# A change to a kernel

A Trainium2 kernel in raw Bass. Each change is traced through the code before it is run; then its result is given, and at the end why.

## The inputs

From the reference program:

~~~python
D_MODEL = 1024
BATCH = 1
SEQ = 1024
DEPTH = 1
DEC_BATCH = 8
DEC_SEQ = 8
PAST_LEN = 8192
PAGE_SIZE = 128
GDN_HEADS = 4
GDN_DK = 128
GDN_DV = 128
CONV_W = 4
GDN_CHUNK = 64
MLA_HEADS = 4
Q_LORA = 256
KV_LORA = 256
QK_NOPE = 128
QK_ROPE = 64
V_DIM = 128
ROPE_THETA = 10000.0
QBLK = 128
N_EXPERTS = 64
TOP_K = 8
N_GROUPS = 8
TOPK_GROUPS = 4
D_EXPERT = 256
D_SHARED = 256
ROUTED_SCALE = 2.5
EXPERT_BLOCK = 128
PLE_DIM = 256
EPS = 1e-6
GDN_QK_W = GDN_HEADS * GDN_DK
GDN_V_W = GDN_HEADS * GDN_DV
CONV_CH = 2 * GDN_QK_W + GDN_V_W
MLA_V_W = MLA_HEADS * V_DIM
MIX_WIDTH = GDN_V_W + MLA_V_W
MLA_Q_W = MLA_HEADS * (QK_NOPE + QK_ROPE)
MLA_SCALE = (QK_NOPE + QK_ROPE) ** -0.5
IN_SIZES = (CONV_CH, GDN_V_W, GDN_HEADS, GDN_HEADS, Q_LORA, KV_LORA, QK_ROPE)
IN_SPLITS = [int(s) for s in np.cumsum(IN_SIZES)[:-1]]
IN_WIDTH = int(sum(IN_SIZES))
kernel_name = 'hybrid_gdn_mla_moe_ple_step'
~~~

The reference program's inputs, by name, type and shape:

~~~text
x_prompt: float32 [1, 1024, 1024]
x_sample: float32 [8, 8, 1024]
p_prompt: float32 [1, 1, 1024, 256]
p_sample: float32 [1, 8, 8, 256]
cache_ckv: float32 [1, 640, 128, 256]
cache_krope: float32 [1, 640, 128, 64]
state_gdn: float32 [1, 8, 4, 128, 128]
state_conv: float32 [1, 8, 3, 1536]
page_table: int32 [8, 64]
g_mix: float32 [1, 1024]
w_in: float32 [1, 1024, 2632]
gdn_conv_w: float32 [1, 4, 1536]
gdn_a_log: float32 [1, 4]
gdn_dt_bias: float32 [1, 4]
gdn_norm: float32 [1, 128]
mla_g_q: float32 [1, 256]
mla_w_uq: float32 [1, 256, 768]
mla_g_kv: float32 [1, 256]
mla_w_uk: float32 [1, 256, 4, 128]
mla_w_uv: float32 [1, 256, 4, 128]
w_out: float32 [1, 1024, 1024]
g_ffn: float32 [1, 1024]
w_router: float32 [1, 1024, 64]
router_bias: float32 [1, 64]
w_exp_gate: float32 [1, 64, 1024, 256]
w_exp_up: float32 [1, 64, 1024, 256]
w_exp_down: float32 [1, 64, 256, 1024]
w_sh_gate: float32 [1, 1024, 256]
w_sh_up: float32 [1, 1024, 256]
w_sh_down: float32 [1, 256, 1024]
g_ple: float32 [1, 1024]
w_ple_gate: float32 [1, 1024, 1024]
w_ple_proj: float32 [1, 256, 1024]
g_final: float32 [1024]
~~~

## The kernel

This version passes the check below. Parts that the changes do not touch are left out, as marked.

~~~python
from collections import namedtuple
from contextlib import ExitStack
import numpy as np
import concourse.bass as bass
from concourse import mybir
F32 = mybir.dt.float32
I32 = mybir.dt.int32
ALU = mybir.AluOpType
ACT = mybir.ActivationFunctionType
AX_X = mybir.AxisListType.X
P = 128
D = 1024
KD = D // P
TP = 8
NT = TP + 1
SB, ST = 8, 8
SR = SB * ST
H = 4
DK = 128
CC = 3 * H
R = 256
RO = 64
# ... lines 23 to 27 left out
MLA_SCALE = float(DK + RO) ** -0.5
# ... lines 29 to 37 left out
LV = 7
TAILS = (64, 0, 32, 0, 64, 0, 32, 32)
MAX_TAIL = 64
# ... lines 41 to 44 left out
    def sb(self, name, shape, dt=F32):
        return self.stack.enter_context(self.nc.sbuf_tensor(name, shape, dt))
# ... lines 47 to 51 left out
    def sem(self, name):
        self.taken.append(self.stack.enter_context(self.nc.semaphore(name)))
        return self.taken[-1]
# ... lines 55 to 81 left out
def phase_gdn(nc, d):
    with ExitStack() as st, Semaphores(nc) as s:
        c = Ctx(nc, st)
        W4 = [P, H, P]
        HALF = P // 2
# ... lines 87 to 92 left out
        ss = c.sb("p1_ss", [P, 1])
# ... lines 94 to 98 left out
        ident = c.sb("p2_ident", [P, P])
# ... lines 100 to 103 left out
        rows_b = c.sb("p2_rows_b", [P, SB])
        dt_bc = c.sb("p2_dt", [P, H])
        ea_bc = c.sb("p2_ea", [P, H])
        eps = c.sb("p2_eps", [P, 1])
# ... lines 108 to 131 left out
        kd = c.sb("p2_kd", [P, 2, H, P])
        QKT = c.sb("p2_QKT", [P, 2, H, P])
        gate = c.sb("p2_gate", [P, 2, H, P])
        LT = c.sb("p2_LT", W4)
        CT = c.sb("p2_CT", [P, 3, H, P])
        Wm = c.sb("p2_W", [P, 2, H, P])
        X = c.sb("p2_X", [P, 2, H, P])
        nwT = c.sb("p2_nwT", W4)
        vn = c.sb("p2_vn", W4)
        S = c.sb("p2_S", W4)
        o = c.sb("p2_o", W4)
        rno = c.sb("p2_rno", [P, H])
        o1 = c.sb("p2_o1", W4)
# ... lines 145 to 152 stand in the diff
        psW = c.ps("p2_psW", W4)
        psX = c.ps("p2_psX", [P, 2, H, HALF])
        psV = c.ps("p2_psV", W4)
        psQ = c.ps("p2_psQ", W4)
# ... lines 157 to 170 left out
        qkv_done = s.sem("p1_qkv_done")
        qkv_out = s.sem("p1_qkv_out")
        conv_done = s.sem("p1_conv_done")
        y_ready = s.sem("p1_y_ready")
# ... lines 175 to 178 left out
        state_in = s.sem("p2_state_in")
# ... lines 180 to 205 left out
        dve_T = s.sem("p2_dve_T")
# ... lines 207 to 228 left out
        s_state_pe = s.sem("p2_s_state_pe")
        s_state_dve = s.sem("p2_s_state_dve")
        s_state_kd = s.sem("p2_s_state_kd")
        STEPS = range(-2, TP + 2)
        def count(t):
# ... lines 234 to 239 stand in the diff
            return X[:, 0, h]
        def TT(h):
            return X[:, 1, h]
        def even(ap, l):
            return ap.rearrange("p (b two n) -> p b two n", two=2, n=1 << l)[:, :, 0]
# ... lines 245 to 250 left out
        with nc.Block() as block:
            @block.sync
            def _(sp):
                def load(p):
                    if p:
                        sp.wait_ge(u_ready, p)
                    sp.dma_start(xb[:], d["x"][p]).then_inc(x_in, 16)
# ... lines 258 to 265 left out
                sp.dma_start(ident[:], d["ident"]).then_inc(p_consts_in, 16)
# ... lines 267 to 278 left out
                for k in STEPS:
                    p = tile(k + 2)
                    if p is not None:
# ... lines 282 to 287 left out
                        if p == TP:
                            sp.wait_ge(tails_ready, 1)
                            sp.dma_start(d["conv_s"], sc[:]).then_inc(tails_stored, 16)
                            sp.wait_ge(qkv_done, 3 * NT)
                            sp.dma_start(Ss, d["state"]).then_inc(state_in, 16)
# ... lines 293 to 297 left out
                sp.wait_ge(s_state_dve, SB)
# ... lines 299 to 304 left out
            def _(pe):
                def heads(dst, lhs, rhs, **k):
                    for h in range(H):
                        i = pe.matmul(dst(h), lhs(h), rhs(h), **({"start": True, "stop": True} | k))
                    return i
# ... lines 310 to 317 left out
                def nat(p, n, first, last):
                    at, w = ((0, ZW), (ZW + LW, TW), (ZW, LW))[n]
                    bank = (psB, psA, psB)[n]
# ... lines 321 to 333 left out
                def qkv(p, m):
                    n = m // 4
                    bank = (psA, psB, psA)[n]
# ... lines 337 to 345 left out
                    if m % 4 == 3:
                        i.then_inc(qkv_done, 1)
                def raw(t):
                    pe.wait_ge(y_ready, t + 1)
# ... lines 350 to 365 left out
                def rows(t):
                    m = 1 if t == TP else 0
                    pe.wait_ge(dve_gc, t + 1)
                    heads(lambda h: psR[:, h], lambda h: gb[:, h], lambda h: tri2[:, m]).then_inc(pe_rows, 1)
# ... lines 370 to 381 left out
                def grams(t):
                    pe.wait_ge(dve_qkT, t + 1)
                    pe.wait_ge(act_kbT, t + 1)
                    heads(lambda h: psQ[:, h], lambda h: kT[:, h], lambda h: kbT[:, h])
                    heads(lambda h: psK[:, h], lambda h: kT[:, h], lambda h: qT[:, h]).then_inc(pe_grams, 1)
                def first(t):
                    pe.wait_ge(pool_C, done(t, 0))
                    heads(lambda h: psW[:, h], lambda h: CT[:, 0, h], lambda h: ident[:]).then_inc(pe_w, 1)
                def below(t, l):
                    if l >= count(t):
# ... lines 392 to 398 stand in the diff
                    if l >= count(t):
# ... lines 400 to 407 stand in the diff
                    pe.wait_ge(dve_TT, done(t, count(t) - 1))
                    pe.wait_ge(pool_kd, t + 1)
                    if t:
                        pe.wait_ge(dve_S, t)
                    heads(lambda h: psV[:, h], lambda h: kbg[:, t % 2, h], TT).then_inc(pe_wT, 1)
                def v_new(t):
                    pe.wait_ge(act_nwT, t + 1)
                    for h in range(H):
                        pe.matmul(psV[:, h], TT(h), vb[:, t % 2, h], start=True, stop=False)
                        i = pe.matmul(psV[:, h], nwT[:, h], S[:, h], start=False, stop=True)
                    i.then_inc(pe_v_new, 1)
                def out(t):
                    pe.wait_ge(act_vn, t + 1)
                    pe.wait_ge(dve_QKT, t + 1)
                    for h in range(H):
                        pe.matmul(psV[:, h], qgT[:, t % 2, h], S[:, h], start=True, stop=False)
                        i = pe.matmul(psV[:, h], QKT[:, t % 2, h], vn[:, h], start=False, stop=True)
                    i.then_inc(pe_out, 1)
                def state(t):
                    pe.wait_ge(act_o, t + 1)
                    heads(lambda h: psV[:, h], lambda h: kd[:, t % 2, h], lambda h: vn[:, h]).then_inc(pe_state, 1)
# ... lines 429 to 434 left out
                def sample_core(t):
                    def by_batch(n, bank, lhs, rhs, cols_of, done):
# ... lines 437 to 444 left out
                        for h in range(H):
                            i = pe.transpose(bank[:, h], vnT[:, h], ident[:])
                        i.then_inc(done, 1)
                    pe.wait_ge(state_in, 16)
                    pe.wait_ge(act_nwT, t + 1)
                    by_batch(0, psW, lambda h: vb[:, t % 2, h], TT, lambda h: nwT[:, h], pe_v_new)
                    pe.wait_ge(dve_vn, 1)
                    pe.wait_ge(dve_QKT, t + 1)
                    by_batch(1, psK, lambda h: vn[:, h], lambda h: QKT[:, t % 2, h], lambda h: qgT[:, t % 2, h], pe_out)
                    for b in range(SB):
# ... lines 455 to 461 stand in the diff
                    if k == -1:
                        pe.wait_ge(consts_in, 16 * 8)
# ... lines 464 to 470 left out
                    for l in range(1, LV):
# ... lines 472 to 511 left out
            def _(act):
                def norm(p):
# ... lines 514 to 518 left out
                    act.activation(ss[:], ss[:], ACT.Sqrt, bias=eps[:], scale=1.0 / D).then_inc(rs_ready, 1)
                def turned_u(p):
                    if p:
                        act.wait_ge(nat_done, 3 * p)
                    for a, bank in enumerate((psA, psB)):
                        act.wait_ge(u_turned, 2 * p + a + 1)
                        act.copy(uT[:, 4 * a:4 * a + 4].rearrange("p k n -> p (k n)"), bank[:]).then_inc(uT_ready, 1)
                def z_out(p):
# ... lines 527 to 529 left out
                    act.copy(zb[:, p % 2, 0:ZW], psB[:, 0:ZW]).then_inc(nat_out, 1)
                def rest_out(p):
# ... lines 532 to 534 left out
                    act.copy(zb[:, p % 2, ZW:ZW + 2 * H], psA[:, RO:RO + 2 * H]).then_inc(nat_out, 1)
                def latents_out(p):
                    act.wait_ge(nat_done, 3 * p + 3)
                    act.copy(lat[:, 0:LW], psB[:]).then_inc(nat_out, 1)
                def silu_y(p):
                    act.wait_ge(conv_done, 3 * p + 3)
                    act.activation(y[:], y[:], ACT.Silu).then_inc(y_ready, 1)
# ... lines 542 to 544 left out
                def gates(t):
# ... lines 546 to 549 left out
                    act.activation(t1[:], t1[:], ACT.Ln, bias=1.0).then_inc(act_softplus, 1)
# ... lines 551 to 568 left out
                def turned(t):
# ... lines 570 to 584 left out
                def out(t):
                    act.wait_ge(pe_out, t + 1)
                    if t:
                        act.wait_ge(dve_o_normed, t)
                    act.copy(o[:], (psK if t == TP else psV)[:]).then_inc(act_o, 1)
                    act.drain()
                    for h in range(H):
                        act.activation(o1[:, h], o[:, h], ACT.Square, accum_out=rno[:, h:h + 1])
# ... lines 593 to 652 left out
            def _(dve):
# ... lines 654 to 669 left out
                def conv(p, n):
                    bank = (psA, psB, psA)[n]
# ... lines 672 to 678 left out
                    dve.wait_ge(qkv_done, 3 * p + n + 1)
                    if p < TP:
                        dve.tensor_copy(qx[:, 4 * n:4 * n + 4, 3:P + 3],
                                        bank[:].rearrange("p (c n) -> p c n", c=4)).then_inc(qkv_out, 1)
                    else:
                        dve.tensor_copy(qs[:, 4 * n:4 * n + 4, :, 3:ST + 3], bank[:].rearrange("p (c n) -> p c n", c=4)[:, :, 0:SR]
                                        .rearrange("p c (b t) -> p c b t", b=SB)).then_inc(qkv_out, 1)
# ... lines 686 to 725 left out
                def normed(t):
# ... lines 727 to 732 left out
                    dve.tensor_tensor(qn[:], psQ[:], bc(rn[:, 0:H].unsqueeze(2), W4), ALU.mult).then_inc(dve_normed, 1)
# ... lines 734 to 739 left out
                def turned(t):
                    dve.wait_ge(pe_turned_qk, t + 1)
                    dve.tensor_copy(kT[:], psK[:])
                    dve.tensor_copy(qT[:], psQ[:]).then_inc(dve_qkT, 1)
# ... lines 744 to 749 left out
                def grams(t):
                    dve.drain()
                    if t:
                        dve.wait_ge(pool_C, done(t - 1, count(t - 1) - 1))
                    dve.wait_ge(pe_grams, t + 1)
                    dve.tensor_tensor(LT[:], psQ[:], dec[:], ALU.mult).then_inc(dve_LT, 1)
                    dve.tensor_tensor(QKT[:, t % 2], psK[:], dec[:], ALU.mult).then_inc(dve_QKT, 1)
                def level(t, l):
                    if l >= count(t):
                        return
                    if l == 0:
                        one = bc(ident[:].unsqueeze(1), W4)
                        dve.wait_ge(pe_w, done(t, 0))
                        dve.tensor_tensor(X[:, 0], one, psW[:], ALU.subtract).then_inc(dve_T, 1)
                        dve.tensor_tensor(X[:, 1], one, CT[:, 0], ALU.subtract).then_inc(dve_TT, 1)
                        return
# ... lines 766 to 771 stand in the diff
                def state(t):
                    dve.wait_ge(pe_state, t + 1)
                    for h in range(H):
                        i = dve.scalar_tensor_tensor(S[:, h], S[:, h], elast[:, t % 2, h:h + 1], psV[:, h],
                                                     ALU.mult, ALU.add)
                    i.then_inc(dve_S, 1)
                def tail_norm(t):
                    dve.wait_ge(act_o_root, t + 1)
                    dve.reciprocal(rno[:], rno[:])
# ... lines 781 to 786 left out
                    dve.tensor_tensor(o1[:], o1[:], gate[:, t % 2], ALU.mult).then_inc(dve_o_normed, 1)
                def sample_core(t):
                    for n, b in ((0, psW), (1, psK)):
                        dve.wait_ge(s_turned_in, n + 1)
                        dve.tensor_copy(vnT, b[:]).then_inc(s_turned_out, 1)
                        if n == 0:
                            dve.wait_ge(pe_v_new, t + 1)
                            dve.tensor_copy(vn[:], psW[:]).then_inc(dve_vn, 1)
                    for b in range(SB):
                        last = ST * (b + 1) - 1
                        dve.wait_ge(s_state_pe, b + 1)
# ... lines 798 to 808 left out
                for k in STEPS:
# ... lines 810 to 852 left out
                    if t == TP:
                        dve.wait_ge(state_in, 16)
# ... lines 855 to 860 left out
            def _(pool):
                def blocks(t, l):
                    if l >= count(t):
                        return
                    if l >= 3:
                        pool.wait_ge(pe_w, done(t, l - 3))
                    elif t:
                        pool.wait_ge(pe_w, done(t - 1, count(t - 1) - 1))
                    if l == 3:
                        pool.wait_ge(dve_TT, done(t, 0))
                    if l == 0 and t:
                        pool.wait_ge(dve_TT, done(t - 1, 0))
                    pool.tensor_tensor(CT[:, l % 3], LT[:], bc(levels[:, l:l + 1], W4), ALU.mult).then_inc(pool_C, 1)
                def zero(t, l):
# ... lines 875 to 878 left out
                    elif t:
                        pool.wait_ge(pe_x, copied(t - 1, count(t - 1) - 1))
                    pool.memset(Wm[:, l % 2], 0.0).then_inc(pool_zeroed, 1)
# ... lines 882 to 892 left out
                def rest(t):
# ... lines 894 to 897 left out
                    pool.tensor_tensor(kd[:, t % 2], kn[:], bc(ek[:].unsqueeze(2), W4), ALU.mult).then_inc(pool_kd, 1)
                pool.wait_ge(consts_in, 16 * 8)
                for k in STEPS:
                    t, f = tile(k), tile(k + 1)
                    if t is not None:
# ... lines 903 to 906 left out
                        for l in range(3, LV):
# ... lines 908 to 913 left out
                    if f is not None:
                        scaled_k(f)
# ... lines 916 to 928 stand in the diff
    G, J, PC = 2, 4, 4
    NC = NPAGE // PC
# ... lines 931 to 938 left out
    half = RO // 2
# ... lines 940 to 959 left out
    ck = Ctx(nc, kept)
    ident = d["sb_ident"] = ck.sb("kept_ident", [P, P])
# ... lines 962 to 964 left out
    with ExitStack() as st, Semaphores(nc) as s:
        c = Ctx(nc, st)
        early = c.sb("at_early", [P, 8960])
        prompt = c.sb("at_prompt", [P, 16896])
        small = c.sb("at_small", [P, 784])
        def part(area, at, *shape):
            n = int(np.prod(shape))
            ap = area[:, at:at + n]
            if len(shape) == 2:
                return ap.rearrange("p (a b) -> p a b", a=shape[0])
            if len(shape) == 4:
                return ap.rearrange("p (a b c e) -> p a b c e", a=shape[0], b=shape[1], c=shape[2])
            if len(shape) == 3:
                return ap.rearrange("p (a b c) -> p a b c", a=shape[0], b=shape[1])
            return ap
# ... lines 980 to 986 left out
        sq = part(early, 5440, 2, 2, R)
# ... lines 988 to 993 left out
        cT = part(early, 8448, 4, P)
        w_out = part(early, 0, KD, D)
        sg = part(early, 8192, DE)
        hs = part(early, 8448, DE)
        hT = part(early, 8704, 2, P)
        KN = part(prompt, 0, H, TP * P)
        KR = part(prompt, 4096, TP * P)[0:RO]
        QN = part(prompt, 5120, 2, H, P)
        QR = part(prompt, 6144, 2, H, P)[0:RO]
        V = part(prompt, 7168, TP, H * DK)
# ... lines 1004 to 1010 stand in the diff
        none = part(prompt, 13312, NQ, E, 2).bitcast(I32)
        pad = part(prompt, 16640, NQ, 2).bitcast(I32)
        oT = part(prompt, 0, 2, KD, P)
        x = part(prompt, 2048, 2, D)
        g_bc = part(prompt, 4096, D)
        hh = part(prompt, 5120, 2, D)
        w_sh = part(prompt, 7168, KD, 2 * DE)
        w_dn = part(prompt, 11264, 2, D)
        n2 = part(prompt, 13312, 2, D)
        nT = part(prompt, 15360, KD, P)
# ... lines 1021 to 1053 left out
        acc = c.sb("at_acc", [P, R])
        ols = c.sb("at_ols", [P, 2, P])
        s_om = c.sb("at_s_om", [P, H, P])
        bias = c.sb("at_bias", [P, E])
        before = c.sb("at_before", [P, P])
# ... lines 1059 to 1065 left out
        rs = part(small, 6, 2)
        eps = part(small, 8, 1)
        mc = part(small, 9, 1)
        den = part(small, 10, 1)
        ss = part(small, 11, 1)
# ... lines 1071 to 1093 left out
        psT = c.ps("at_psT", [P, TP, P])
# ... lines 1095 to 1105 left out
        tile_in = [s.sem(f"at_tile_in{u}") for u in range(2)]
        rooted = s.sem("at_rooted")
# ... lines 1108 to 1131 left out
        sc_qr = s.sem("at_sc_qr")
        sc_lat = s.sem("at_sc_lat")
        sc_qrT = s.sem("at_sc_qrT")
# ... lines 1135 to 1141 stand in the diff
        o_done = s.sem("at_o_done")
        o_out = s.sem("at_o_out")
# ... lines 1144 to 1172 left out
        h_ready = s.sem("mx_h_ready")
        m_rooted = s.sem("mx_rooted")
        n_ready = s.sem("mx_n_ready")
# ... lines 1176 to 1199 left out
        def at_slot(k, lag):
            return k - lag if 0 <= k - lag < N else None
# ... lines 1202 to 1220 left out
        with nc.Block() as block:
            @block.sync
            def _(sp):
# ... lines 1224 to 1268 left out
                def more_v(v):
                    back = chunk(at_unit(v, 1))
# ... lines 1271 to 1338 left out
            def _(pool):
# ... lines 1340 to 1348 left out
                def more_v(v):
                    back = chunk(at_unit(v, 1))
# ... lines 1351 to 1389 left out
            def _(pe):
# ... lines 1391 to 1397 left out
                def turn_latents(bank, i, sem):
# ... lines 1399 to 1404 left out
                def nope(bank, cT_, w, sem):
# ... lines 1406 to 1410 left out
                def ropes(bank, cT_, i, sem):
# ... lines 1412 to 1415 left out
                    pe.transpose(bank[0:RO, 2], kr[:, i % 2].rearrange("p a n -> p (a n)"), ident[:]).then_inc(sem, 1)
                def turn_qr(bank, i, sem):
# ... lines 1418 to 1467 left out
                def scores(n):
# ... lines 1469 to 1476 left out
                    for k in range(0, (t + 1) * P, 512):
                        w = min(512, (t + 1) * P - k)
                        out = psS[:, at + k:at + k + w]
                        pe.matmul(out, QN[:, t % 2, h], KN[:, h, k:k + w], start=True, stop=False)
# ... lines 1481 to 1493 stand in the diff
                    pe.wait_ge(pt_low, n + 1)
                    if high(n):
# ... lines 1496 to 1714 left out
            def _(act):
                def root(i):
                    u = i % 2
                    act.wait_ge(tile_in[u], 48 * (i // 2) + 48)
                    if i >= 2:
                        act.wait_ge(normed, i - 1)
                    for a in range(2):
                        act.activation(sq[:, u, a], lt[:, u, R * a:R * a + R], ACT.Square, accum_out=rn[:, u, a:a + 1])
                    act.drain()
                    act.activation(rn[:, u], rn[:, u], ACT.Sqrt, bias=eps[:], scale=1.0 / R).then_inc(rooted, 1)
# ... lines 1725 to 1755 left out
                def exp(n):
# ... lines 1757 to 1763 left out
                    act.activation(pb[:, u, 0:(t + 1) * P], psS[:, at:at + (t + 1) * P], ACT.Exp, bias=mx[:, u:u + 1],
                                   scale=MLA_SCALE, accum_out=rs[:, u:u + 1]).then_inc(p_ready, 1)
# ... lines 1766 to 1772 left out
                def out(n):
                    t, h = n // H, n % H
                    act.wait_ge(o_done, n + 1)
                    if t >= 2 and h == 0:
                        act.wait_ge(o_stored[t % 2], 16 * (t // 2))
                    act.copy(om[:, t % 2, h], psO[:, 0]).then_inc(o_out, 1)
                def s_exp(k):
# ... lines 1780 to 1785 left out
                    act.activation(s_pb[:, k % 2, 0:w], ssS[:, 0:w], ACT.Exp, bias=nm[:, k:k + 1], scale=MLA_SCALE,
                                   accum_out=sums[:, k:k + 1]).then_inc(s_p_ready, 1)
# ... lines 1788 to 1793 left out
                def more_v(v):
                    back = chunk(at_unit(v, 1))
# ... lines 1796 to 1845 left out
                def front(t):
                    u = t % 2
                    act.wait_ge(h_ready, t + 1)
                    act.activation(x[:, u], hh[:, u], ACT.Square, accum_out=ss[:])
                    act.drain()
                    act.activation(ss[:], ss[:], ACT.Sqrt, bias=eps[:], scale=1.0 / D).then_inc(m_rooted, 1)
# ... lines 1852 to 1855 left out
                for t in range(NT):
# ... lines 1857 to 1863 left out
                    act.copy(nT[:, 4:8], psT[:, 4:8]).then_inc(nT_ready, 1)
# ... lines 1865 to 1874 left out
                    act.copy(hT[:], psT[:, 0:2]).then_inc(hT_ready, 1)
                    more_v(vb)
            @block.vector
            def _(dve):
# ... lines 1879 to 1887 left out
                def norm(i):
                    u = i % 2
                    dve.wait_ge(rooted, i + 1)
# ... lines 1891 to 1900 left out
                    rope(kr[:, u], (tk[:, 0:1], tk[:, 1:2]), lt[:, u, LW:LW + RO].rearrange("p (a n) -> p a n", a=2), i,
                         lambda a, k: bc(a, [P, k, half])).then_inc(normed, 1)
# ... lines 1903 to 1918 left out
                def copy2(t):
                    bank = psL if t else psO
# ... lines 1921 to 1934 stand in the diff
                    dve.wait_ge(scored, n + 1)
                    last = psS[:, at + t * P:at + (t + 1) * P]
# ... lines 1937 to 1941 left out
                def low(n):
                    w = min(4, n // H + 1)
                    dve.wait_ge(turned, n + 1)
                    if n >= 2:
                        dve.wait_ge(o_done, n - 1)
                    dve.tensor_copy(pts[:, n % 2, 0:w], psT[:, 0:w]).then_inc(pt_low, 1)
# ... lines 1948 to 1972 left out
                def s_scale():
# ... lines 1974 to 1976 left out
                    dve.tensor_scalar(acc[:], acc[:], mc[:], None, ALU.mult).then_inc(acc_ready, 1)
# ... lines 1978 to 1984 left out
                dve.memset(eps[:], EPS).then_inc(eps_ready, 1)
# ... lines 1986 to 2018 left out
                for k in range(LAST):
                    v = unit_on(k)
                    n = at_slot(k, 0)
                    t, h = (TP, 0) if n is None else (n // H, n % H)
                    more = t + 1 < TP
# ... lines 2024 to 2030 stand in the diff
                        low(at_slot(k, 1))
                    if finished(v, 2) is not None:
# ... lines 2033 to 2045 left out
                def residual(t):
# ... lines 2047 to 2050 left out
                    dve.tensor_tensor(hh[:, u], x[:, u], psS[:], ALU.add).then_inc(h_ready, 1)
                def norm_mix(t):
# ... lines 2053 to 2060 left out
                    dve.scalar_tensor_tensor(n2[:, u], hh[:, u], ss[:], g_bc[:], ALU.mult, ALU.mult).then_inc(n_ready, 1)
# ... lines 2062 to 2099 left out
                def shared(t):
                    dve.wait_ge(shared_done, t + 1)
                    dve.tensor_tensor(hh[:, t % 2], hh[:, t % 2], psS[:], ALU.add).then_inc(m_acc_ready, 1)
# ... lines 2103 to 2230 left out
def phase_experts(nc, d):
    HC = DE // P
    MORE = NT * P * TOPK // (P + 1)
    NG_E = E // len(TAILS)
    ident, order, perm = (d["sb_" + n] for n in ("ident", "order", "perm"))
    ck = Ctx(nc, d["kept"])
    wg = ck.sb("kept_wg", [P, 2, KD, DE])
    wu = ck.sb("kept_wu", [P, 2, KD, DE])
# ... lines 2239 to 2245 stand in the diff
        ple_in = s.sem("p8_ple_in")
        p_turned = s.sem("p8_p_turned")
        pT_ready = s.sem("p8_pT_ready")
        p_projected = s.sem("p8_p_projected")
        p_kept = s.sem("p8_p_kept")
# ... lines 2251 to 2258 left out
        rows_b = c.sb("p8_rows_b", [MAX_TAIL, E], I32)
# ... lines 2260 to 2271 left out
        pT = c.ps("p8_pT", [P, KD, P])
# ... lines 2273 to 2297 left out
        h_ready = s.sem("p8_h_ready")
# ... lines 2299 to 2321 left out
        def turn_at(g, j):
            n = len(TAILS)
            g, j = g + j // n, j % n
            over = isinstance(g, int) and g == NG_E
# ... lines 2326 to 2390 left out
        with nc.Block() as block:
# ... lines 2392 to 2462 left out
            def _(pe):
# ... lines 2464 to 2471 left out
                def products(t):
# ... lines 2473 to 2476 left out
                    if is_in(t, -1):
                        pe.wait_ge(h_ready, t.e)
# ... lines 2479 to 2485 left out
                    pe.wait_ge(h_ready, t.e + 1)
# ... lines 2487 to 2499 left out
                pe.transpose(pTt[0:E, 2 * P + MAX_TAIL:2 * P + 2 * MAX_TAIL], idx_raw[0:MAX_TAIL, 1, :, 1].bitcast(F32),
                             ident[0:MAX_TAIL, 0:MAX_TAIL]).then_inc(table_turned, 1)
# ... lines 2502 to 2514 left out
                def turn_p(t, bank, at):
                    for k in range(2):
                        i = pe.transpose(bank[:, at + k], pt[:, t, k * P:(k + 1) * P], ident[:])
                    return i
                wpp, end = ple["w_ple_proj"], turn_at(NG_E, 0)
                pe.wait_ge(ple_in, 80)
                pT_free(end)
                for t in range(4):
                    i = turn_p(t, pT, 2 * t)
                i.then_inc(p_turned, 1)
# ... lines 2525 to 2532 stand in the diff
                        pe.wait_ge(ya_out, end.e + 1)
                    if n >= 2:
                        pe.wait_ge(p_kept, n - 1)
                    for a in range(2):
                        cols = slice(512 * a, 512 * a + 512)
                        for k in range(2):
                            i = pe.matmul(pY[:, 1 - n % 2, cols], ple["pT"][:, n, k], wpp[:, k, cols], start=(k == 0), stop=(k == 1))
                    i.then_inc(p_projected, 1)
                    if n == 0:
                        turn_p(8, pT, 0).then_inc(p_turned, 1)
            @block.scalar
            def _(act):
                def xa(t):
                    act.wait_ge(turned_a, t.e + 1)
                    act.copy(xT[:, t.u, 4:8, 0:P], pT[:, 4:8]).then_inc(xa_act, 1)
                def step(t):
# ... lines 2549 to 2554 left out
                    if is_in(t, -1):
                        act.wait_ge(h_ready, t.e)
# ... lines 2557 to 2564 left out
                act.wait_ge(p_turned, 1)
                for a in range(2):
                    i = act.copy(ple["pT"][:, 2 * a:2 * a + 2].rearrange("p t k n -> p (t k) n"), pT[:, 4 * a:4 * a + 4])
# ... lines 2568 to 2575 stand in the diff
            def _(dve):
                def xa(t):
                    dve.wait_ge(turned_a, t.e + 1)
                    dve.tensor_copy(xT[:, t.u, 0:4, 0:P], pT[:, 0:4]).then_inc(xa_dve, 1)
# ... lines 2580 to 2587 left out
                def step(t):
# ... lines 2589 to 2605 left out
                    dve.tensor_tensor(hT[:, :, 0:n], sg[:, :, 0:n], pU[:, :, 0:n], ALU.mult).then_inc(h_ready, 1)
# ... lines 2607 to 2642 left out
                    i = dve.tensor_copy(w_b[b][:], pTp[:, E * (n + 1):E * (n + 2)])
                i.then_inc(tables_ready, 1)
                xa(turn_at(0, 0))
# ... lines 2646 to 2652 stand in the diff
            def further(eng, body):
                total = eng.value_load(lst[0:1, 2:3], min_val=0, max_val=MORE)
                with eng.If(total > 1):
# ... lines 2656 to 2714 left out
            def _(dve):
                def body(n):
                    dve.wait_ge(f_turned, n)
                    dve.tensor_copy(xT[:, 0, :, 0:P], pT[:]).then_inc(f_x_out, 1)
# ... lines 2719 to 2721 left out
def phase_combine(nc, d, m):
    ident, ple = d["sb_ident"], d["sb_ple"]
    wpg, wpp, g1, g2 = ple["w_ple_gate"], ple["w_ple_proj"], ple["g_ple"], ple["g_final"]
    pT, early = ple["pT"], ple["early"]
    E0 = early.shape[1]
# ... lines 2727 to 2735 stand in the diff
        yo = c.sb("p9_y", [P, D])
        further = c.sb("p9_projected", [P, NT - E0, D])
        psT = c.ps("p9_psT", [P, KD, P])
# ... lines 2739 to 2746 stand in the diff
        gated = s.sem("p9_gated")
        projected = s.sem("p9_projected_done")
        kept_out = s.sem("p9_projected_out")
        gate_ready = s.sem("p9_gate_ready")
        h_ready = s.sem("p9_h_ready")
        y_ready = s.sem("p9_y_ready")
        y_stored = s.sem("p9_y_stored")
        def half(a):
            return slice(512 * a, 512 * a + 512)
        with nc.Block() as block:
# ... lines 2757 to 2769 stand in the diff
            def _(pe):
                def project(n):
                    if n >= 2:
                        pe.wait_ge(kept_out, n - 1)
                    for a in range(2):
                        for k in range(2):
                            i = pe.matmul(psP[n % 2][:, half(a)], pT[:, E0 + n, k], wpp[:, k, half(a)],
                                          start=(k == 0), stop=(k == 1))
                    i.then_inc(projected, 1)
                def turn(t):
                    pe.wait_ge(n_ready, t + 1)
# ... lines 2781 to 2783 left out
                    i.then_inc(turned, 1)
                def gates(t, a):
                    pe.wait_ge(nT_ready, t + 1)
                    if t:
                        pe.wait_ge(gate_ready, 2 * t - 1 + a)
# ... lines 2789 to 2795 left out
                for t in range(NT):
                    gates(t, 0)
                    if t + 1 < NT:
                        turn(t + 1)
# ... lines 2800 to 2838 stand in the diff
            def _(dve):
                def keep(n):
# ... lines 2841 to 2864 stand in the diff
                front(0)
# ... lines 2866 to 2875 stand in the diff
    same_b = (i[:, None] // ST == i[None, :] // ST) & (i[:, None] < SR) & (i[None, :] < SR)
    tri_s = tri * same_b
    levels = np.zeros((P, LV, P), np.float32)
    for n in range(LV):
        s = 1 << n
        levels[:, n, :] = (i[:, None] // (2 * s) == i[None, :] // (2 * s)) & (i[:, None] // s % 2 == 0) & (i[None, :] // s % 2 == 1)
    half = RO // 2
    inv = 10000.0 ** (-np.arange(half, dtype=np.float32) / np.float32(half)).astype(np.float32)
# ... lines 2884 to 2921 left out
def layout(v):
# ... lines 2923 to 2925 left out
    ck = v['cache_ckv'][0]
# ... lines 2927 to 2998 left out
~~~

## The check

Each version is built for the chip and then run in the instruction-level simulator with its race detector on. The run must end, and the outputs must be finite and agree with the reference within bounds. A version can fail by a data race, a semaphore race, a deadlock, NaN or inf, wrong values, a read of memory that it has not written, or a refusal by the build. The simulator fills memory that was never written with NaN and refuses most reads of bytes that still belong to an earlier tile.

## Change 1, to the kernel above

~~~diff
--- before.py
+++ after.py
@@ -145,8 +145,8 @@
         oT = c.sb("p2_oT", W4)
         over = wq[:].rearrange("p k n -> p (k n)")
         Ss = over[:, 0:SB * H * P].rearrange("p (b h n) -> p b h n", b=SB, h=H)
-        kdb = over[:, SB * H * P:(SB + 1) * H * P].rearrange("p (h n) -> p h n", h=H)
-        vnT = over[:, (SB + 1) * H * P:(SB + 2) * H * P].rearrange("p (h n) -> p h n", h=H)
+        kdb = over[:, SB * H * P:2 * SB * H * P].rearrange("p (b h n) -> p b h n", b=SB, h=H)
+        vnT = over[:, 2 * SB * H * P:(2 * SB + 1) * H * P].rearrange("p (h n) -> p h n", h=H)
         qs = qx[:].rearrange("p c n -> p (c n)")[:, 0:CC * SB * (ST + 3)].rearrange("p (c b n) -> p c b n", c=CC, b=SB)
         psA = c.ps("p1_psA", [P, 512])
         psB = c.ps("p1_psB", [P, 512])
@@ -234,6 +234,8 @@
             return 3 if t == TP else LV
         def done(t, l):
             return LV * t + l + 1
+        def below_done(t, l):
+            return (LV - 1) * t + l + 1
         def copied(t, l):
             return (LV - 1) * t + l
         def T(h):
@@ -392,7 +394,7 @@
                         return
                     off = psW[:].rearrange("p h n -> p (h n)")
                     pe.wait_ge(pool_C, done(t, l))
-                    pe.wait_ge(dve_T, done(t, l - 1))
+                    pe.wait_ge(dve_T, below_done(t, l - 1))
                     heads(lambda h: off[:, HALF * h:HALF * h + HALF].rearrange("p (b n) -> p b n", n=1 << l),
                           lambda h: CT[:, l % 3, h], lambda h: even(T(h), l)).then_inc(pe_w, 1)
                 def inverse(t, l):
@@ -400,8 +402,9 @@
                         return
                     pe.wait_ge(dve_TT, done(t, l - 1))
                     pe.wait_ge(act_W, copied(t, l))
-                    heads(lambda h: psX[:, 0, h].rearrange("p (b n) -> p b n", n=1 << l),
-                          TT, lambda h: even(Wm[:, l % 2, h], l))
+                    if l < count(t) - 1:
+                        heads(lambda h: psX[:, 0, h].rearrange("p (b n) -> p b n", n=1 << l),
+                              TT, lambda h: even(Wm[:, l % 2, h], l))
                     heads(lambda h: psX[:, 1, h].rearrange("p (b n) -> p b n", n=1 << l),
                           lambda h: Wm[:, l % 2, h], lambda h: odd(TT(h), l)).then_inc(pe_x, 1)
                 def turned_w(t):
@@ -455,7 +458,7 @@
                         pe.wait_ge(s_state_kd, b + 1)
                         if b >= 2:
                             pe.wait_ge(s_state_dve, b - 1)
-                        heads(lambda h: (psV, psQ)[b % 2][:, h], lambda h: kdb[:, h], lambda h: vn[:, h]).then_inc(s_state_pe, 1)
+                        heads(lambda h: (psV, psQ)[b % 2][:, h], lambda h: kdb[:, b, h], lambda h: vn[:, h]).then_inc(s_state_pe, 1)
                 pe.wait_ge(p_consts_in, 48)
                 for k in STEPS:
                     t, f, p = tile(k), tile(k + 1), tile(k + 2)
@@ -766,6 +769,8 @@
                     dve.wait_ge(pe_x, copied(t, l))
                     dve.drain()
                     for b, ready_b in ((0, dve_T), (1, dve_TT)):
+                        if b == 0 and l == count(t) - 1:
+                            continue
                         own = all_heads(X[:, b], l, b)
                         off = psX[:, b].rearrange("p h n -> p (h n)").rearrange("p (b n) -> p b n", n=1 << l)
                         dve.tensor_tensor(own, own, off, ALU.subtract).then_inc(ready_b, 1)
@@ -916,13 +921,10 @@
                         rest(f)
                         pool.wait_ge(dve_LT, f + 1)
                         blocks(f, 0)
-                pool.wait_ge(state_in, 16)
+                pool.wait_ge(qkv_done, 3 * NT)
+                pool.drain()
                 for b in range(SB):
-                    if b:
-                        pool.wait_ge(s_state_pe, b)
-                    else:
-                        pool.drain()
-                    pool.tensor_scalar(kdb, kd[:, TP % 2], rows_b[:, b:b + 1], None, ALU.mult).then_inc(s_state_kd, 1)
+                    pool.tensor_scalar(kdb[:, b], kd[:, TP % 2], rows_b[:, b:b + 1], None, ALU.mult).then_inc(s_state_kd, 1)
 def phase_latents(nc, d, m):
     phase_attention(nc, d)
 def phase_attention(nc, d):
@@ -1004,7 +1006,6 @@
         pts = part(prompt, 11264, 2, TP, P)
         pb = part(prompt, 13312, 2, TP * P)
         om = part(prompt, 15360, 2, H, P)
-        dg = part(prompt, 16384, 2, P)
         s_qn = part(prompt, 11264, H, SR)
         e_base = part(prompt, 11520, 2, E)
         pages_all = part(prompt, 11648, G * NC, J * PC).bitcast(I32)
@@ -1135,7 +1136,7 @@
         scored = s.sem("at_scored")
         max_ready = s.sem("at_max_ready")
         p_ready = s.sem("at_p_ready")
-        diag_ready = s.sem("at_diag_ready")
+        divided = s.sem("at_divided")
         turned = s.sem("at_turned")
         pt_low = s.sem("at_pt_low")
         pt_high = s.sem("at_pt_high")
@@ -1481,13 +1482,13 @@
                         i = pe.matmul(out, QR[:, t % 2, h], KR[:, k:k + w], start=False, stop=True)
                     i.then_inc(scored, 1)
                 def turn(n):
-                    pe.wait_ge(diag_ready, n + 1)
+                    pe.wait_ge(divided, n + 1)
                     if n >= 1:
                         pe.wait_ge(pt_low, n)
                         if high(n - 1):
                             pe.wait_ge(pt_high, high(n - 1))
                     for b in range(n // H + 1):
-                        i = pe.matmul(psT[:, b], pb[:, n % 2, b * P:(b + 1) * P], dg[:, n % 2], start=True, stop=True)
+                        i = pe.transpose(psT[:, b], pb[:, n % 2, b * P:(b + 1) * P], ident[:])
                     i.then_inc(turned, 1)
                 def weigh(n):
                     t, h = n // H, n % H
@@ -1921,14 +1922,12 @@
                     dve.wait_ge(p_qr, t + 1)
                     dve.tensor_copy(KR[:, t * P:(t + 1) * P], bank[0:RO, 2])
                     rope_q(bank, t + 1).then_inc(c_qr, 1)
-                def diag(n):
-                    u = n % 2
+                def divide(n):
+                    u, w = n % 2, (n // H + 1) * P
                     dve.wait_ge(p_ready, n + 1)
                     dve.reciprocal(rs[:, u:u + 1], rs[:, u:u + 1])
                     dve.drain()
-                    if n >= 2:
-                        dve.wait_ge(turned, n - 1)
-                    dve.tensor_scalar(dg[:, u], ident[:], rs[:, u:u + 1], None, ALU.mult).then_inc(diag_ready, 1)
+                    dve.tensor_scalar(pb[:, u, 0:w], pb[:, u, 0:w], rs[:, u:u + 1], None, ALU.mult).then_inc(divided, 1)
                 def row_max(n):
                     t, u = n // H, n % 2
                     at = 512 * u if t < 4 else 0
@@ -2024,7 +2023,7 @@
                     if finished(v, 2) is not None:
                         s_ols(finished(v, 2))
                     if at_slot(k, 1) is not None:
-                        diag(at_slot(k, 1))
+                        divide(at_slot(k, 1))
                     if at_unit(v, 0) is not None:
                         s_row_max(at_unit(v, 0))
                     if at_slot(k, 1) is not None:
@@ -2239,7 +2238,7 @@
     wd = ck.sb("kept_wd", [P, 2, DE // P, D])
     ple = {"w_ple_gate": ck.sb("kept_wpg", [P, KD, D]), "w_ple_proj": ck.sb("kept_wpp", [P, 2, D]),
            "g_ple": ck.sb("kept_g1", [P, D]), "g_final": ck.sb("kept_g2", [P, D]),
-           "pT": ck.sb("kept_pT", [P, NT, 2, P]), "early": ck.sb("kept_projected", [P, 4, D])}
+           "pT": ck.sb("kept_pT", [P, NT, 2, P]), "early": ck.sb("kept_projected", [P, 5, D])}
     d["sb_ple"] = ple
     with ExitStack() as st, Semaphores(nc) as s:
         c = Ctx(nc, st)
@@ -2525,8 +2524,8 @@
                 for t in range(4, 8):
                     i = turn_p(t, (pG, pU)[t // 2 - 2][:].rearrange("p m (q n) -> p (m q) n", q=2), 2 * (t % 2))
                 i.then_inc(p_turned, 1)
-                for n in range(4):
-                    pe.wait_ge(pT_ready, 1)
+                for n in range(5):
+                    pe.wait_ge(pT_ready, 2 if n >= 4 else 1)
                     if n == 0:
                         pe.wait_ge(yb_out, end.tails)
                     if n == 1:
@@ -2568,8 +2567,9 @@
                 i.then_inc(pT_ready, 1)
                 act.wait_ge(p_turned, 2)
                 for a, bank in enumerate((pG, pU)):
-                    act.copy(ple["pT"][:, 4 + 2 * a:6 + 2 * a].rearrange("p t k n -> p (t k) n"),
-                             bank[:].rearrange("p m (q n) -> p (m q) n", q=2))
+                    i = act.copy(ple["pT"][:, 4 + 2 * a:6 + 2 * a].rearrange("p t k n -> p (t k) n"),
+                                 bank[:].rearrange("p m (q n) -> p (m q) n", q=2))
+                i.then_inc(pT_ready, 1)
                 act.wait_ge(p_turned, 3)
                 act.copy(ple["pT"][:, 8], pT[:, 0:2]).then_inc(pT_ready, 1)
             @block.vector
@@ -2646,7 +2646,7 @@
                 xb(turn_at(0, 0))
                 rows_of(turn_at(0, 2))
                 turns_of(dve, step)
-                for n in range(4):
+                for n in range(5):
                     dve.wait_ge(p_projected, n + 1)
                     dve.tensor_copy(ple["early"][:, n], pY[:, 1 - n % 2]).then_inc(p_kept, 1)
         with nc.Block() as block:
@@ -2727,9 +2727,9 @@
     with d["kept"], ExitStack() as st, Semaphores(nc) as s:
         c = Ctx(nc, st)
         eps = c.sb("p9_eps", [P, 1])
-        hh = c.sb("p9_h", [P, 3, D])
+        hh = c.sb("p9_h", [P, 4, D])
         sq = c.sb("p9_sq", [P, D])
-        ss = c.sb("p9_ss", [P, 2])
+        ss = c.sb("p9_ss", [P, 3])
         n3 = c.sb("p9_n3", [P, D])
         nT = c.sb("p9_nT", [P, 2, KD, P])
         gate = c.sb("p9_gate", [P, D])
@@ -2739,8 +2739,9 @@
         psG = c.ps("p9_psG", [P, D])
         psP = [c.ps(f"p9_psP{u}", [P, D]) for u in range(2)]
         consts_in = s.sem("p9_consts_in")
-        tile_in = [s.sem(f"p9_tile_in{u}") for u in range(3)]
+        tile_in = [s.sem(f"p9_tile_in{u}") for u in range(4)]
         rooted = s.sem("p9_rooted")
+        last_rooted = s.sem("p9_last_rooted")
         n_ready = s.sem("p9_n_ready")
         turned = s.sem("p9_turned")
         nT_ready = s.sem("p9_nT_ready")
@@ -2757,13 +2758,13 @@
             @block.sync
             def _(sp):
                 def load(t):
-                    sp.dma_start(hh[:, t % 3], d["acc"][t]).then_inc(tile_in[t % 3], 16)
-                for t in range(3):
+                    sp.dma_start(hh[:, t % 4], d["acc"][t]).then_inc(tile_in[t % 4], 16)
+                for t in range(4):
                     load(t)
                 for t in range(NT):
                     sp.wait_ge(y_ready, t + 1)
-                    if t + 3 < NT:
-                        load(t + 3)
+                    if t + 4 < NT:
+                        load(t + 4)
                     sp.dma_start(d["y"][t], yo[:]).then_inc(y_stored, 16)
                 sp.wait_ge(y_stored, 16 * NT)
             @block.tensor
@@ -2800,39 +2801,41 @@
                     gates(t, 1)
             @block.scalar
             def _(act):
-                def root(a):
+                def root(a, sem):
                     act.drain()
-                    act.activation(ss[:, a:a + 1], ss[:, a:a + 1], ACT.Sqrt, bias=eps[:], scale=1.0 / D).then_inc(rooted, 1)
+                    act.activation(ss[:, a:a + 1], ss[:, a:a + 1], ACT.Sqrt, bias=eps[:], scale=1.0 / D).then_inc(sem, 1)
                 def square(t):
-                    act.wait_ge(tile_in[t % 3], 16 * (t // 3) + 16)
-                    if t:
-                        act.wait_ge(n_ready, t)
-                    act.activation(sq[:], hh[:, t % 3], ACT.Square, accum_out=ss[:, 0:1])
-                    root(0)
+                    a = t % 2
+                    act.wait_ge(tile_in[t % 4], 16 * (t // 4) + 16)
+                    if t >= 2:
+                        act.wait_ge(n_ready, t - 1)
+                    act.activation(sq[:], hh[:, t % 4], ACT.Square, accum_out=ss[:, a:a + 1])
+                    root(a, rooted)
                 def turn(t):
                     act.wait_ge(turned, t + 1)
                     act.copy(nT[:, t % 2, 0:4], psT[:, 0:4])
                     act.copy(nT[:, t % 2, 4:8], psT[:, 4:8]).then_inc(nT_ready, 1)
                 def gates(t, a):
                     if t:
-                        act.wait_ge(h_ready, 2 * t)
+                        act.wait_ge(h_ready, 2 * t - 1 + a)
                     act.wait_ge(gated, 2 * t + a + 1)
                     act.activation(gate[:, half(a)], psG[:, half(a)], ACT.Sigmoid).then_inc(gate_ready, 1)
                 def last_square(t):
                     act.wait_ge(h_ready, 2 * t + 2)
                     if t:
                         act.wait_ge(y_ready, t)
-                    act.activation(sq[:], hh[:, t % 3], ACT.Square, accum_out=ss[:, 1:2])
-                    root(1)
+                    act.activation(sq[:], hh[:, t % 4], ACT.Square, accum_out=ss[:, 2:3])
+                    root(2, last_rooted)
                 act.wait_ge(consts_in, 1)
                 square(0)
+                square(1)
                 turn(0)
                 for t in range(NT):
-                    if t + 1 < NT:
-                        square(t + 1)
                     gates(t, 0)
                     if t + 1 < NT:
                         turn(t + 1)
+                    if t + 2 < NT:
+                        square(t + 2)
                     gates(t, 1)
                     last_square(t)
             @block.vector
@@ -2841,24 +2844,25 @@
                     dve.wait_ge(projected, n + 1)
                     dve.tensor_copy(further[:, n], psP[n % 2][:]).then_inc(kept_out, 1)
                 def front(t):
-                    dve.wait_ge(rooted, 2 * t if t else 1)
-                    dve.reciprocal(ss[:, 0:1], ss[:, 0:1])
+                    a = t % 2
+                    dve.wait_ge(rooted, t + 1)
+                    dve.reciprocal(ss[:, a:a + 1], ss[:, a:a + 1])
                     dve.drain()
                     dve.wait_ge(turned, t)
-                    dve.scalar_tensor_tensor(n3[:], hh[:, t % 3], ss[:, 0:1], g1[:], ALU.mult, ALU.mult).then_inc(n_ready, 1)
-                def back(t):
+                    dve.scalar_tensor_tensor(n3[:], hh[:, t % 4], ss[:, a:a + 1], g1[:], ALU.mult, ALU.mult).then_inc(n_ready, 1)
+                def back(t, a):
                     part = early[:, t] if t < E0 else further[:, t - E0]
-                    for a in range(2):
-                        dve.wait_ge(gate_ready, 2 * t + a + 1)
-                        dve.tensor_tensor(gate[:, half(a)], gate[:, half(a)], part[:, half(a)], ALU.mult)
-                        dve.drain()
-                        dve.tensor_tensor(hh[:, t % 3, half(a)], hh[:, t % 3, half(a)], gate[:, half(a)], ALU.add).then_inc(h_ready, 1)
-                    dve.wait_ge(rooted, min(2 * t + 3, 2 * NT))
-                    dve.reciprocal(ss[:, 1:2], ss[:, 1:2])
+                    dve.wait_ge(gate_ready, 2 * t + a + 1)
+                    dve.tensor_tensor(gate[:, half(a)], gate[:, half(a)], part[:, half(a)], ALU.mult)
+                    dve.drain()
+                    dve.tensor_tensor(hh[:, t % 4, half(a)], hh[:, t % 4, half(a)], gate[:, half(a)], ALU.add).then_inc(h_ready, 1)
+                def out(t):
+                    dve.wait_ge(last_rooted, t + 1)
+                    dve.reciprocal(ss[:, 2:3], ss[:, 2:3])
                     dve.drain()
                     if t:
                         dve.wait_ge(y_stored, 16 * t)
-                    dve.scalar_tensor_tensor(yo[:], hh[:, t % 3], ss[:, 1:2], g2[:], ALU.mult, ALU.mult).then_inc(y_ready, 1)
+                    dve.scalar_tensor_tensor(yo[:], hh[:, t % 4], ss[:, 2:3], g2[:], ALU.mult, ALU.mult).then_inc(y_ready, 1)
                 dve.memset(eps[:], EPS).then_inc(consts_in, 1)
                 for n in range(2):
                     keep(n)
@@ -2866,10 +2870,13 @@
                 for n in range(2, NT - E0):
                     keep(n)
                 dve.drain()
+                front(1)
                 for t in range(NT):
-                    if t + 1 < NT:
-                        front(t + 1)
-                    back(t)
+                    back(t, 0)
+                    if t + 2 < NT:
+                        front(t + 2)
+                    back(t, 1)
+                    out(t)
 def constants():
     i = np.arange(P)
     tri = (i[:, None] <= i[None, :]).astype(np.float32)
~~~

### Trace

1. Hunks in order:
- `kdb` grows to SB slots; `vnT` moves inside `over` (`wq`).
- `below_done` is new; `below` waits on `dve_T` with it.
- `inverse` skips the `psX[:, 0]` products at the last level, and DVE skips `X[:, 0]` and its `dve_T`.
- Sample state matmuls read `kdb[:, b, h]`. Pool waits `qkv_done` instead of `state_in`, drains once and drops the `s_state_pe` waits.
- `dg` and `diag_ready` go. `divide` scales `pb` in place, `divided` replaces the semaphore, and `turn` transposes with `ident`.
- `kept_projected` goes from 4 to 5 tiles, with a fifth projection and an extra `pT_ready`.
- Combine: `hh` has 4 slots, `ss` 3 columns, `last_rooted` is new, and the ACT and DVE orders change.

2. Do the `over` slices fit? SB\*H\*P is 4096. `Ss` is 0:4096, `kdb` 4096:8192, `vnT` 8192:8704. The allocation of `wq` is left out. The flattening `p k n`, KD = 8 and 12 column blocks of 128 give 12288 elements if it holds all qkv weights. The slices are disjoint.

3. May Pool overwrite `wq` before state arrives? The old `state_in` wait implied SP's `wait_ge(qkv_done, 3 * NT)`. Pool now makes that wait itself: 27, three increments for each of nine tiles, all on PE. So the last weight read is complete. `kd` comes from `rest(8)` on Pool, and `pool.drain()` separates it. `rows_b` is an input whose load is unseen; Pool's opening `consts_in` wait of 128 is its printed gate.

4. Removed `s_state_pe` waits: they protected a single `kdb`. Each b now has its own slot, written once and read after `s_state_kd >= b + 1`. The bank alternation still has `s_state_dve >= b - 1`. `vnT` is written by DVE after `s_turned_in`, which PE reaches past `state_in`. Nothing overlaps.

5. Does `dve_T` count correctly? Prompt tiles have levels 0..6. Increments come at levels 0..5, six per tile. `below(0, 1)` waits 1, `below(0, 6)` waits 6. `below(3, 1)` waits 19, which is 18 plus level 0. For TP, count is 3: `below(8, 1)` waits 49 and `below(8, 2)` waits 50; increments are 48 + 2 = 50. All are reachable and exact. Any other `dve_T` wait would be in unseen lines.

6. Is the last T needed? Printed reads of `T(h)` are only in `below`, through `even`. W products, `v_new` and `by_batch` use `TT`. At level 6 the TT half is still computed: `psX[:, 1]` is written by four single matmuls with start and stop, and DVE waits on `pe_x` before reading. `psX` is 512 fp32, one bank, but no group stays open across another's start. The next tile's write to `X[:, 0]` waits `pe_w` of that tile, after PE's `below(t, 6)`. The skip is harmless.

7. Attention algebra: the old product gave pb[q, k] / rs[q] at [k, q]; scaling rows and transposing gives the same. `divide` waits `p_ready`, drains after the reciprocal, and writes w = (t+1)\*128 columns, exactly what `turn` reads. For n = 0, w = 128; for n = 31, w = 1024. The in-place operands coincide exactly, so this is not the partial overlap the Trainium skill warns about for the two-port vector mode.

8. Can `exp(n + 2)` overwrite `pb` while DVE scales it? Its wait is left out. It had to protect PE's read in `turn(n)`, and that read now follows `divided >= n + 1`, so protection of the PE read covers DVE too. The removed DVE wait `turned >= n - 1` guarded `dg`; `low(n - 1)` on the same queue had already waited `turned >= n`, so nothing else loses ordering.

9. Experts: `pT_ready` becomes 1 after tiles 0–3, 2 after 4–7, 3 after tile 8, all on ACT. PE at n = 4 waits 2. ACT reaches 2 after `p_turned >= 2`, issued before the projection loop, so there is no cycle. The tile 8 transpose into `pT` happens at n = 0 past `pT_ready >= 1`. For n = 4, `pY[:, 1]` was last used at n = 2; `p_kept >= 3` closes it. DVE copies five tiles to slots 0..4.

10. Space: experts gains 4096 bytes per partition. Named kept tiles there are wg 16, wu 16, wd 16, wpg 32, wpp 8, gains 8, pT 9, early 20: 125 KiB, against about 208 usable. The remaining tiles are left out, so the total cannot be formed. Combine adds hh 16, sq 4, n3 4, nT 8, gate 4, yo 4, further 4 × 4 = 16: 56 KiB, 181 with the above plus the small kept tables.

11. Combine slots: loads 0..3 fill slots 0..3. `load(4)` follows `y_ready >= 1`, after DVE's `out(0)` and therefore after ACT's last square. Tile 8 waits 16\*2+16 = 48 on slot 0, its third load.

12. `ss` columns: `square(2)` rewrites column 0 after `n_ready >= 1`, so after `front(0)`'s read. `square(8)` waits 7, meaning `front(6)`. Column 2: `last_square(t)` waits `y_ready >= t`. `rooted` and `last_rooted` each count one per tile, matching `t + 1`.

13. `gate`: ACT `gates(t, a)` waits `h_ready >= 2t - 1 + a`. `back(t-1, 0)` makes 2t-1 and `back(t-1, 1)` makes 2t. Each half is thus freed exactly by its reader.

14. Is there a cycle at the start? ACT does squares 0 and 1 with no `n_ready` wait. `front(1)` waits `turned >= 1`, which needs only `front(0)` and whatever projections PE does first. Project 3 needs `kept_out >= 2`, given by keeps 0 and 1 before `front(0)`. The PE loop bound over projections is unseen; the DVE side uses `NT - E0` = 4.

15. Middle trip t = 3: DVE `back(3, 0)` needs `gate_ready` 7. `front(5)` needs `rooted` 6 from `square(5)`, which ACT runs before `gates(3, 1)`, and `turned` 5 from PE's `turn(4)`, fed by `front(4)` a trip earlier. `square(5)` needs `load(5)`, after `y_ready` 2, `out(1)`, already enabled by `last_square(1)`. Then `back(3, 1)` gives `h_ready` 8, `last_square(3)` runs, and `out(3)` follows. At t = 7 and 8 the `t + 2` calls vanish on both sides. No cycle appears.

16. Same-engine hazards: both reciprocals are followed by drains, and `back` keeps its drain. `n3` is rewritten only after `turned >= t`. `nT[(t+1) % 2]` is rewritten after `gated >= 2t + 1`, past PE's `gates(t-1, 1)`. Closed.

17. No fault follows from the printed lines. The riskiest new access is DVE's in-place write to `pb`, closed toward PE by `pe.wait_ge(divided, n + 1)`. What remains is the 4 KiB growth in experts and the unseen waits. The forecast is a pass.

Verdict before the run: it passes the check (chance of passing: 84 in 100).

### Result

The version passed the check. It also gave the right result on a Trainium2 chip.

## Why change 1 passed

A near version failed with a data race:

~~~text
RaceCondition: Single-core race (core 0)
READ(kept_pT) without proper synchronization with prior op WRITE(kept_pT) which is Activation instruction #985, but this READ is only synchronized with Activation instructions through #984.
Prior Instruction I-22988 : ACT TensorCopy wait:S[p8_p_turned]>=2 out=[dt.float32@kept_pT_set+1024:[[2304, 128], [1, 512]]] in=[dt.float32@p8_pG_set:[[512, 128], [1, 512]]] 
[cut]
~~~

From that version to this one:

~~~diff
--- before.py
+++ after.py
@@ -2526,5 +2526,5 @@
                 i.then_inc(p_turned, 1)
                 for n in range(5):
-                    pe.wait_ge(pT_ready, 1)
+                    pe.wait_ge(pT_ready, 2 if n >= 4 else 1)
                     if n == 0:
                         pe.wait_ge(yb_out, end.tails)
@@ -2568,6 +2568,7 @@
                 act.wait_ge(p_turned, 2)
                 for a, bank in enumerate((pG, pU)):
-                    act.copy(ple["pT"][:, 4 + 2 * a:6 + 2 * a].rearrange("p t k n -> p (t k) n"),
-                             bank[:].rearrange("p m (q n) -> p (m q) n", q=2))
+                    i = act.copy(ple["pT"][:, 4 + 2 * a:6 + 2 * a].rearrange("p t k n -> p (t k) n"),
+                                 bank[:].rearrange("p m (q n) -> p (m q) n", q=2))
+                i.then_inc(pT_ready, 1)
                 act.wait_ge(p_turned, 3)
                 act.copy(ple["pT"][:, 8], pT[:, 0:2]).then_inc(pT_ready, 1)
~~~

The projection loop grows to `range(5)`, so PE now reads `ple["pT"][:, 4]` inside the experts block. That tile is written by ACT after `act.wait_ge(p_turned, 2)`, while tiles 0 to 3 are written before the first `pT_ready` increment.

The line that keeps the read right is `pe.wait_ge(pT_ready, 2 if n >= 4 else 1)`, fed by the new `i.then_inc(pT_ready, 1)` on the second of the two ACT copies. PE issues the transposes behind `p_turned` 2 before the loop, and ACT's copies do not wait for a projection, so the stronger wait closes no cycle.

The near version waited for 1 at every n, and the copies of tiles 4 to 7 signalled nothing. Its message names just this: a READ of `kept_pT` against ACT instruction #985, a copy with `wait:S[p8_p_turned]>=2` from `p8_pG` at offset 1024, which is tile 4 (4 × 2 × 128), ordered only through #984.

The kernel before the change projected only n = 0 to 3 in this loop, so a count of 1 covered every tile read there; tiles 4 to 8 were read in `phase_combine`, after the experts blocks. The rule comes from the message and the code: a wait covers only writes up to the increment it counts.

The trace in hindsight. The forecast was right. Step 9 decided it: `pT_ready` is 1 after tiles 0 to 3, 2 after tiles 4 to 7 and 3 after tile 8, and PE waits for 2 at n = 4. Step 17 called the `pb` write the riskiest access, while the near version broke at the `pT` read that step 9 had closed.

Step 2 (the size of `wq`), step 8 (the wait in `exp`), step 10 (the space total) and step 14 (PE's loop of `project`) rested on left-out lines. The pass settles the fit in memory, and the race detector reported nothing on `pb` or on `wq`; the start of the combine phase did not hang.

To carry over. When a loop that consumes tiles of a shared buffer is lengthened, find the instruction that writes each newly read tile, and check that the read is ordered behind it, for example that it, or, if it is compute, a later compute instruction or a drain on its engine, carries the increment that the wait counts.
